# A change to a kernel

A Trainium2 kernel in Tile. Each change is traced through the code before it is run; then its result is given, and at the end why.

## The inputs

From the reference program:

~~~python
D_MODEL = 2048
BATCH = 1
SEQ = 256
DEPTH = 1
CHUNK = 64
CONV_WIDTH = 1024
CONV_K = 3
SGU_WIDTH = 1024
SGU_HEADS = 8
SGU_HEAD_DIM = SGU_WIDTH // SGU_HEADS
SGU_BLOCK = 128
N_BRANCH = 2
IN_COLS = 3 * CONV_WIDTH + 2 * SGU_WIDTH + N_BRANCH * D_MODEL
N_GROUPS = 4
EXPERTS_PER_GROUP = 4
N_EXPERTS = N_GROUPS * EXPERTS_PER_GROUP
TOP_K_INNER = 2
D_EXPERT = D_MODEL // 4
EPS = 1e-6
kernel_name = 'hybrid_shortconv_sgu_hiermoe_block'
_drawn_inputs = setup_inputs
def setup_inputs(seed: int = 0) -> dict:
    key = jax.random.key(seed)
    ks = jax.random.split(key, 20)
    f32 = jnp.float32
    nrm = lambda k, shape, scale: jax.random.normal(k, shape, f32) * scale
    L = DEPTH
    return {
        'x': jax.random.normal(ks[0], (BATCH, SEQ, D_MODEL), f32),
        'norm_mix_g': 1.0 + nrm(ks[1], (L, D_MODEL), 0.02),
        'w_in': nrm(ks[2], (L, D_MODEL, IN_COLS), D_MODEL ** -0.5),
        'conv_w': nrm(ks[3], (L, CONV_K, CONV_WIDTH), CONV_K ** -0.5),
        'sgu_ln_g': 1.0 + nrm(ks[4], (L, SGU_WIDTH), 0.02),
        'sgu_ln_b': nrm(ks[5], (L, SGU_WIDTH), 0.02),
        'sgu_w_s': nrm(ks[6], (L, SGU_HEADS, SGU_BLOCK, SGU_BLOCK), SGU_BLOCK ** -0.5),
        'sgu_b_s': 1.0 + nrm(ks[7], (L, SGU_HEADS, SGU_BLOCK), 0.02),
        'w_up_conv': nrm(ks[8], (L, CONV_WIDTH, D_MODEL), CONV_WIDTH ** -0.5),
        'w_up_sgu': nrm(ks[9], (L, SGU_WIDTH, D_MODEL), SGU_WIDTH ** -0.5),
        'w_out': nrm(ks[10], (L, D_MODEL, D_MODEL), D_MODEL ** -0.5),
        'norm_ffn_g': 1.0 + nrm(ks[11], (L, D_MODEL), 0.02),
        'w_router_group': nrm(ks[12], (L, D_MODEL, N_GROUPS), D_MODEL ** -0.5),
        'b_router_group': nrm(ks[13], (L, N_GROUPS), 0.01),
        'w_router_expert': nrm(ks[14], (L, D_MODEL, N_EXPERTS), D_MODEL ** -0.5),
        'b_router_expert': nrm(ks[15], (L, N_EXPERTS), 0.01),
        'w_exp_gate': nrm(ks[16], (L, N_EXPERTS, D_MODEL, D_EXPERT), D_MODEL ** -0.5),
        'w_exp_up': nrm(ks[17], (L, N_EXPERTS, D_MODEL, D_EXPERT), D_MODEL ** -0.5),
        'w_exp_down': nrm(ks[18], (L, N_EXPERTS, D_EXPERT, D_MODEL), D_EXPERT ** -0.5),
        'norm_final_g': 1.0 + nrm(ks[19], (D_MODEL,), 0.02),
    }
def setup_inputs(seed=0):
    import zlib
    import numpy as np
    out = dict(_drawn_inputs(seed))
    spreads = {}
    factors = {'sgu_ln_g': 8.0,
     'sgu_ln_b': 8.0,
     'sgu_b_s': 5.62,
     'norm_ffn_g': 3.001,
     'b_router_group': 8.0,
     'b_router_expert': 8.0,
     'norm_final_g': 2.91}
    for name, (base, spread) in spreads.items():
        noise = np.random.default_rng([zlib.crc32(name.encode()), seed]).standard_normal(out[name].shape)
        drawn = base * np.exp(spread * noise) if base else spread * noise
        out[name] = __import__('jax').numpy.asarray(drawn.astype(out[name].dtype))
    for name, factor in factors.items():
        out[name] = (out[name] * factor).astype(out[name].dtype)
    return out
~~~

## The kernel

This version passes the check below.

~~~python
from contextlib import ExitStack
import concourse.bass as bass
import concourse.tile as tile
from concourse import mybir
from concourse._compat import with_exitstack
from concourse.masks import make_identity
F32 = mybir.dt.float32
F32R = mybir.dt.float32r
I32 = mybir.dt.int32
AF = mybir.ActivationFunctionType
ALU = mybir.AluOpType
AX = mybir.AxisListType
P = 128
D = 2048
KD = D // P
NT = 2
S = NT * P
CW = 1024
SW = 1024
HEADS = 8
NG = 4
EPG = 4
NE = NG * EPG
DE = 512
SLOT = 64
CH = 512
EPS = 1e-6
@with_exitstack
def hybrid_block_kernel(
    ctx: ExitStack,
    tc: tile.TileContext,
    x, norm_mix_g, w_in, conv_w, sgu_ln_g, sgu_ln_b, sgu_w_s, sgu_b_s,
    w_up_conv, w_up_sgu, w_out, norm_ffn_g, w_rg, b_rg, w_re, b_re,
    w_gate, w_up, w_down, norm_final_g, out,
):
    nc = tc.nc
    PSUM = bass.MemoryType.PSUM
    pool = ctx.enter_context(tc.tile_pool(name="sb", bufs=1))
    ps = ctx.enter_context(tc.tile_pool(name="ps", bufs=2, space=PSUM))
    def t8(shape, dt, tag, bufs, name):
        return pool.tile(shape, dt, tag=tag, bufs=bufs, name=name)
    NRAW, NHI, NLO, NX8, NY8, NM4 = 6, 3, 3, 6, 4, 7
    BUFS = {"raw": NRAW, "x8": NX8, "y8": NY8}
    def raw_tile(tag="raw"):
        return t8([P, 4, CH], F32, tag, BUFS[tag], "raw")
    def x8(shape, dt, name):
        return t8(shape, dt, "x8", NX8, name)
    def y8(shape, dt, name):
        return t8(shape, dt, "y8", NY8, name)
    def m4(shape, dt, name):
        return t8(list(shape), dt, "m4", NM4, name)
    def k2(shape, dt, name):
        return t8(list(shape), dt, "k2", 2, name)
    def k1(shape, dt, name):
        return t8(list(shape), dt, "k1", 2, name)
    def acc():
        return ps.tile([P, CH], F32, tag="acc", bufs=4, name="acc")
    def tp():
        return ps.tile([P, CH], F32, tag="tp", bufs=2, name="tp")
    def tok():
        return ps.tile([P, CH], F32, tag="tok", bufs=2, name="tok")
    def f32(ap):
        return ap.bitcast(F32)
    prm = pool.tile([64, P], F32, name="prm")
    nc.scalar.dma_start(out=prm[0:16], in_=norm_mix_g[0].rearrange("(k p) -> k p", p=P))
    nc.scalar.dma_start(out=prm[16:40], in_=conv_w[0].rearrange("r (k p) -> (r k) p", p=P))
    nc.scalar.dma_start(out=prm[40:48], in_=sgu_b_s[0])
    nc.scalar.dma_start(out=prm[48:64], in_=norm_ffn_g[0].rearrange("(k p) -> k p", p=P))
    xr = x[0].rearrange("(t p) d -> t p d", p=P)
    h = [pool.tile([P, D], F32, name=f"h{t}") for t in range(NT)]
    win = w_in[0]
    VC = 3 * CW + SW
    first = [raw_tile() for _ in range(4)]
    rows = win[:, VC:VC + CH].rearrange("(q a p) c -> q p a c", q=4, p=P)
    def load_x(q):
        cs = slice(q * CH, (q + 1) * CH)
        for t in range(NT):
            nc.sync.dma_start(out=h[t][:, cs], in_=xr[t][:, cs])
    load_x(0)
    for j in range(4):
        nc.sync.dma_start(out=first[0][:, j], in_=rows[0][:, j])
    for q in range(1, 4):
        load_x(q)
        nc.sync.dma_start(out=first[q], in_=rows[q])
    ident = pool.tile([P, P], F32, name="ident")
    make_identity(nc, ident)
    fold = pool.tile([P, SLOT], F32, name="fold")
    nc.gpsimd.tensor_tensor(fold, ident[:, 0:SLOT], ident[:, SLOT:P], op=ALU.add)
    one = pool.tile([P, 1], F32, name="one")
    nc.gpsimd.memset(one, 1.0)
    ones = one.to_broadcast([P, P])
    before = pool.tile([P, P], F32R, name="before")
    beforef = k2([P, P], F32, "beforef")
    nc.gpsimd.affine_select(out=beforef, in_=ones, pattern=[[1, P]], base=0, channel_multiplier=-1,
                            compare_op=ALU.is_gt, fill=0.0)
    nc.vector.tensor_copy(before, beforef)
    oner = pool.tile([P, 1], F32R, name="oner")
    nc.vector.tensor_copy(oner, one)
    iota1 = pool.tile([P, SLOT], F32, name="iota1")
    nc.gpsimd.iota(iota1, pattern=[[1, SLOT]], base=1, channel_multiplier=0,
                   allow_small_or_imprecise_dtypes=True)
    lower = pool.tile([P, 4, 4], F32, name="lower")
    nc.gpsimd.affine_select(out=lower, in_=one.unsqueeze(2).to_broadcast([P, 4, 4]),
                            pattern=[[1, 4], [-1, 4]], base=0, channel_multiplier=0,
                            compare_op=ALU.is_gt, fill=0.0)
    mhalf = pool.tile([P, NT], F32, name="mhalf")
    nc.gpsimd.memset(mhalf, -0.5)
    warm = k1([P, NT], F32, "warm")
    nc.scalar.activation(warm, mhalf, AF.Gelu_apprx_tanh)
    pps = tp()
    nc.tensor.transpose(pps[:, 0:64], prm, ident[0:64, 0:64])
    pT = pool.tile([P, 64], F32, name="pT")
    nc.vector.tensor_copy(pT, pps[:, 0:64])
    g_mix, cw, bs, g_ffn = pT[:, 0:16], pT[:, 16:40], pT[:, 40:48], pT[:, 48:64]
    def split(rw):
        out_ = []
        for i in range(2):
            hi = t8([P, 2, CH], F32R, "hi", NHI, "whi")
            lo = t8([P, 2, CH], F32R, "lo", NLO, "wlo")
            half = rw[:, 2 * i:2 * i + 2]
            nc.scalar.activation(hi, half, AF.Copy)
            nc.vector.tensor_sub(lo, half, f32(hi))
            out_.append((hi, lo))
        return out_
    def load(src, tag="raw"):
        rw = raw_tile(tag=tag)
        nc.sync.dma_start(out=rw, in_=src)
        return rw
    def step(a, rw, lhs, i, nk):
        for n, (hi, lo) in enumerate(split(rw)):
            k0 = 4 * i + 2 * n
            for j in range(2):
                for t in range(NT):
                    lh, ll = lhs(k0 + j, t)
                    nc.tensor.matmul(a[t], lh, hi[:, j], start=(k0 + j == 0), stop=False)
                    nc.tensor.matmul(a[t], ll, hi[:, j], start=False, stop=False)
            for t in range(NT):
                for j in range(2):
                    nc.tensor.matmul(a[t], lhs(k0 + j, t)[0], lo[:, j], start=False, stop=(k0 + j == nk - 1))
    def strip(w, c0, lhs, nk):
        a = [acc() for _ in range(NT)]
        for i in range(nk // 4):
            step(a, load(w[i * CH:(i + 1) * CH, c0:c0 + CH].rearrange("(a p) c -> p a c", p=P)), lhs, i, nk)
        return a
    def of(tiles):
        def get(k, t):
            q = tiles[k // 4]
            return q[:, k % 4, 0, t * P:(t + 1) * P], q[:, k % 4, 1, t * P:(t + 1) * P]
        return get
    xT = [x8([P, 4, 2, S], F32R, f"xT{i}") for i in range(4)]
    x_of = of(xT)
    ssq1 = pool.tile([P, NT, 4], F32, name="ssq1")
    r1 = pool.tile([P, NT], F32, name="r1")
    v0 = [acc() for _ in range(NT)]
    def turn(q):
        for k in range(4 * q, 4 * q + 4):
            if k % 2 == 0:
                pt = tp() if k % 4 == 0 else tok()
            o = (k % 2) * S
            for t in range(NT):
                nc.tensor.transpose(pt[:, o + t * P:o + (t + 1) * P], h[t][:, k * P:(k + 1) * P], ident)
            hi, lo = xT[q][:, k % 4, 0, :], xT[q][:, k % 4, 1, :]
            nc.scalar.activation(hi, pt[:, o:o + S], AF.Copy, scale=g_mix[:, k:k + 1])
            nc.vector.scalar_tensor_tensor(lo, pt[:, o:o + S], g_mix[:, k:k + 1], f32(hi),
                                           op0=ALU.mult, op1=ALU.subtract)
    turn(0)
    for q in range(4):
        if q < 3:
            turn(q + 1)
        step(v0, first[q], x_of, q, KD)
        if q == 1:
            for c in range(4):
                for t in range(NT):
                    junk = k2([P, CH], F32, "junk")
                    nc.scalar.activation(junk, h[t][:, c * CH:(c + 1) * CH], AF.Square, accum_out=ssq1[:, t, c:c + 1])
    nc.vector.reduce_sum(r1, ssq1, axis=AX.X)
    def rsqrt_mean(dst, ssq, n):
        nc.vector.tensor_scalar(dst, ssq, 1.0 / n, EPS, op0=ALU.mult, op1=ALU.add)
        nc.gpsimd.tensor_tensor(dst, dst, mhalf[:, 0:dst.shape[1]], op=ALU.pow)
    rsqrt_mean(r1, r1, D)
    def split_to(dst, k, src):
        hi, lo = dst[k // 4][:, k % 4, 0, :], dst[k // 4][:, k % 4, 1, :]
        nc.scalar.activation(hi, src, AF.Copy)
        nc.vector.tensor_sub(lo, src, f32(hi))
    def yh_tile(name):
        return y8([P, 4, 2, S], F32R, name)
    ln_g = m4([P, SW], F32, "ln_g")
    nc.scalar.dma_start(out=ln_g, in_=sgu_ln_g[0].partition_broadcast(P))
    ln_b = m4([P, SW], F32, "ln_b")
    nc.scalar.dma_start(out=ln_b, in_=sgu_ln_b[0].partition_broadcast(P))
    wsT = m4([P, HEADS, P], F32, "wsT")
    wsr = m4([P, HEADS, P], F32, "wsr")
    nc.scalar.dma_start(out=wsr, in_=sgu_w_s[0].rearrange("h i j -> i h j"))
    for q in range(2):
        pt = tp()
        for j in range(4):
            nc.tensor.transpose(pt[:, j * P:(j + 1) * P], wsr[:, 4 * q + j, :], ident)
        nc.vector.tensor_copy(wsT[:, 4 * q:4 * q + 4, :], pt.rearrange("p (h i) -> p h i", h=4))
    nc.vector.memset(wsT[64:P, :, 0:64], 0.0)
    vt = y8([P, NT, SW], F32, "v")
    v = [vt[:, t] for t in range(NT)]
    for s in range(2):
        a = v0 if s == 0 else strip(win, VC + s * CH, x_of, KD)
        for t in range(NT):
            nc.scalar.activation(v[t][:, s * CH:(s + 1) * CH], a[t], AF.Gelu_apprx_tanh, scale=r1[:, t:t + 1])
    mv = pool.tile([P, NT, 2], F32, name="mv")
    rv = pool.tile([P, NT], F32, name="rv")
    for t in range(NT):
        st = pool.tile([P, 2, nc.vector.BN_STATS_DIM], F32, name=f"bn{t}")
        for s in range(2):
            nc.vector.bn_stats(out=st[:, s, :], in_=v[t][:, s * CH:(s + 1) * CH])
        nc.vector.bn_aggr(out=mv[:, t, :], in_=st)
    nc.vector.tensor_scalar_add(rv, mv[:, :, 1], EPS)
    nc.gpsimd.tensor_tensor(rv, rv, mhalf, op=ALU.pow)
    for t in range(NT):
        nc.vector.tensor_scalar(v[t], v[t], mv[:, t, 0:1], rv[:, t:t + 1], op0=ALU.subtract, op1=ALU.mult)
        nc.vector.tensor_mul(v[t], v[t], ln_g)
        nc.vector.tensor_add(v[t], v[t], ln_b)
    ut = y8([P, NT, SW], F32, "u")
    u = [ut[:, t] for t in range(NT)]
    for s in range(2):
        a = strip(win, VC - SW + s * CH, x_of, KD)
        for t in range(NT):
            nc.scalar.activation(u[t][:, s * CH:(s + 1) * CH], a[t], AF.Gelu_apprx_tanh, scale=r1[:, t:t + 1])
    z = []
    for s in range(2):
        zt = m4([P, NT, CH], F32, f"z{s}")
        a = strip(win, CW + s * CH, x_of, KD)
        for t in range(NT):
            nc.scalar.activation(zt[:, t, :], a[t], AF.Copy, scale=r1[:, t:t + 1])
        a = strip(win, 2 * CW + s * CH, x_of, KD)
        for t in range(NT):
            nc.vector.scalar_tensor_tensor(zt[:, t, :], a[t], r1[:, t:t + 1], zt[:, t, :],
                                           op0=ALU.mult, op1=ALU.mult)
        z.append(zt)
    for t in range(NT):
        for q in range(2):
            vm = tok()
            for j in range(4):
                hd = 4 * q + j
                nc.tensor.matmul(vm[:, j * P:(j + 1) * P], wsT[:, hd, :], v[t][:, hd * P:(hd + 1) * P],
                                 start=True, stop=True)
            for j in range(4):
                hd = 4 * q + j
                cs = slice(hd * P, (hd + 1) * P)
                nc.vector.scalar_tensor_tensor(u[t][:, cs], vm[:, j * P:(j + 1) * P], bs[:, hd:hd + 1],
                                               u[t][:, cs], op0=ALU.add, op1=ALU.mult)
    yB = [yh_tile(f"yB{i}") for i in range(2)]
    for k in range(8):
        if k % 2 == 0:
            pt = tp()
        o = (k % 2) * S
        for t in range(NT):
            nc.tensor.transpose(pt[:, o + t * P:o + (t + 1) * P], u[t][:, k * P:(k + 1) * P], ident)
        split_to(yB, k, pt[:, o:o + S])
    yA = [yh_tile(f"yA{i}") for i in range(2)]
    for s in range(2):
        a = strip(win, s * CH, x_of, KD)
        b = m4([P, NT, CH], F32, f"b{s}")
        for t in range(NT):
            nc.scalar.activation(b[:, t, :], a[t], AF.Copy, scale=r1[:, t:t + 1])
        for q in range(4):
            k = 4 * s + q
            pt = tp()
            for n, src in enumerate((z[s], b)):
                for t in range(NT):
                    nc.tensor.transpose(pt[:, n * S + t * P:n * S + (t + 1) * P],
                                        src[:, t, q * P:(q + 1) * P], ident)
            c = k1([P, S], F32, "conv")
            nc.scalar.activation(c, pt[:, 0:S], AF.Copy, scale=cw[:, 16 + k:17 + k])
            nc.vector.scalar_tensor_tensor(c[:, 1:S], pt[:, 0:S - 1], cw[:, 8 + k:9 + k], c[:, 1:S],
                                           op0=ALU.mult, op1=ALU.add)
            nc.vector.scalar_tensor_tensor(c[:, 2:S], pt[:, 0:S - 2], cw[:, k:k + 1], c[:, 2:S],
                                           op0=ALU.mult, op1=ALU.add)
            nc.vector.tensor_mul(c, c, pt[:, S:2 * S])
            split_to(yA, k, c)
    gc0 = 3 * CW + 2 * SW
    gf_bc = [m4([P, 1024], F32, f"gf{q}") for q in range(2)]
    wr = pool.tile([P, KD, NG + NE], F32, name="wr")
    rb = pool.tile([P, NG + NE], F32, name="rb")
    ssq2 = pool.tile([P, NT, 4], F32, name="ssq2")
    def gates(s):
        g = []
        for n in range(2):
            a = strip(win, gc0 + n * D + s * CH, x_of, KD)
            gt_ = m4([P, NT, CH], F32, f"gate{n}_{s}")
            for t in range(NT):
                nc.scalar.activation(gt_[:, t, :], a[t], AF.Sigmoid, scale=r1[:, t:t + 1])
            g.append(gt_)
        return g
    def merge(s, ga, gb):
        a = strip(w_up_conv[0], s * CH, of(yA), 8)
        for t in range(NT):
            nc.vector.tensor_mul(ga[:, t, :], ga[:, t, :], a[t])
        a = strip(w_up_sgu[0], s * CH, of(yB), 8)
        for t in range(NT):
            nc.vector.tensor_mul(gb[:, t, :], gb[:, t, :], a[t])
            nc.vector.tensor_add(ga[:, t, :], ga[:, t, :], gb[:, t, :])
        mT = x8([P, 4, 2, S], F32R, f"mT{s}")
        for q in range(4):
            if q % 2 == 0:
                pt = tp()
            o = (q % 2) * S
            for t in range(NT):
                nc.tensor.transpose(pt[:, o + t * P:o + (t + 1) * P], ga[:, t, q * P:(q + 1) * P], ident)
            split_to([mT], q, pt[:, o:o + S])
        return mT
    def out_rows(s, c, mT):
        cs = slice(c * CH, (c + 1) * CH)
        a = [acc() for _ in range(NT)]
        step(a, load(w_out[0, s * CH:(s + 1) * CH, cs].rearrange("(a p) c -> p a c", p=P)), of([mT]), 0, 4)
        for t in range(NT):
            nc.vector.tensor_add(h[t][:, cs], h[t][:, cs], a[t])
    def expert_side(c):
        cs = slice(c * CH, (c + 1) * CH)
        for q in range(2):
            pt = tp()
            for n in range(2):
                k = 4 * c + 2 * q + n
                for t in range(NT):
                    nc.tensor.transpose(pt[:, n * S + t * P:n * S + (t + 1) * P], h[t][:, k * P:(k + 1) * P], ident)
            hT = m4([P, 2, S], F32, "hT")
            if q:
                nc.vector.tensor_copy(hT.rearrange("p n s -> p (n s)"), pt)
            else:
                nc.scalar.copy(hT.rearrange("p n s -> p (n s)"), pt)
            for n in range(2):
                k = 4 * c + 2 * q + n
                nc.tensor.matmul(lg_ps[0:NG + NE, 0:S], wr[:, k, :], hT[:, n], start=(k == 0), stop=(k == KD - 1))
        for t in range(NT):
            jk = k2([P, CH], F32, "jk")
            nc.scalar.activation(jk, h[t][:, cs], AF.Square, accum_out=ssq2[:, t, c:c + 1])
        return hT
    def both_parts(c):
        for t in range(NT):
            hg = k2([P, CH], F32, "hg")
            nc.gpsimd.tensor_mul(hg, h[t][:, c * CH:(c + 1) * CH], gf_bc[c // 2][:, (c % 2) * CH:(c % 2 + 1) * CH])
            nc.scalar.activation(hgH[t][:, c * CH:(c + 1) * CH], hg, AF.Copy)
            nc.vector.tensor_sub(hgL[t][:, c * CH:(c + 1) * CH], hg, f32(hgH[t][:, c * CH:(c + 1) * CH]))
    NATIVE, NATIVE_OUT, AHEAD, WARM, ONV = 6, 1000, 2, 16, (1, 3)
    GAT, XAT = 2, 26
    tiles = []
    for g in range(NG):
        last = g == NG - 1
        old = [("down", g - 1, j, c) for c in range(4) for j in range(EPG)] if g else []
        own = [("down", g, j, c) for c in range(4) for j in range(2)]
        own += [("down", g, j, c) for j in (2, 3) for c in range(4)]
        for j in range(EPG):
            for i in range(4):
                for part in range(2):
                    tiles.append(("in", g, j, i, part))
                    if old and (last or part):
                        tiles.append(old.pop(0))
                    elif last and j > 1 and (j == 2 or part):
                        tiles.append(own.pop(0))
    tiles += own
    loaded = {}
    where = ["y8"] * 4 + ["x8"] + ["raw"] * 6 + ["x8"]
    ring = ["raw"] * 6 + ["x8"]
    while len(where) < len(tiles):
        if len(where) == XAT:
            ring = ["raw"] * 6
        ring.append(ring.pop(0))
        where.append(ring[-1])
    def fetch(n):
        if n in loaded:
            return
        kind, g, j, c = tiles[n][:4]
        e = g * EPG + j
        if kind == "in":
            src = (w_up if tiles[n][4] else w_gate)[0, e].rearrange("(a p) c -> p a c", p=P)[:, 4 * c:4 * c + 4, :]
        else:
            src = w_down[0, e].rearrange("(a p) c -> p a c", p=P)[:, :, c * CH:(c + 1) * CH]
        end = n == len(tiles) - 1
        rw = raw_tile(where[n])
        for a in range(0, 4, 2 if end else 4):
            b = a + (2 if end else 4)
            nc.sync.dma_start(out=rw[:, a:b], in_=src[:, a:b])
        loaded[n] = rw
    gs = gates(0)
    mT = merge(0, *gs)
    for s in range(1, 4):
        gs = gates(s)
        if s == 1:
            for q in range(2):
                nc.scalar.dma_start(out=gf_bc[q],
                                    in_=norm_ffn_g[0, q * 1024:(q + 1) * 1024].partition_broadcast(P))
            nc.scalar.dma_start(out=wr[:, :, 0:NG], in_=w_rg[0].rearrange("(k p) g -> p k g", p=P))
            nc.scalar.dma_start(out=wr[:, :, NG:], in_=w_re[0].rearrange("(k p) g -> p k g", p=P))
            nc.scalar.dma_start(out=rb[:, 0:NG], in_=b_rg[0].partition_broadcast(P))
            nc.scalar.dma_start(out=rb[:, NG:], in_=b_re[0].partition_broadcast(P))
            nc.vector.tensor_mul(wr, wr, g_ffn.unsqueeze(2).to_broadcast([P, KD, NG + NE]))
        if s < 3:
            for c in range(4):
                out_rows(s - 1, c, mT)
            mT = merge(s, *gs)
        else:
            fetch(0)
            fetch(1)
            m3 = merge(s, *gs)
            for c in range(4):
                out_rows(s - 1, c, mT)
                fetch(c + 2)
    lg_ps = tok()
    hgH = [x8([P, D], F32R, f"hgH{t}") for t in range(NT)]
    hgL = [x8([P, D], F32R, f"hgL{t}") for t in range(NT)]
    for c in range(4):
        out_rows(3, c, m3)
        fetch(6 + c)
        hT = expert_side(c)
        if c < 3:
            both_parts(c)
    fetch(10)
    fetch(11)
    sm = pool.tile
    ss = sm([P, NT], F32, name="ss")
    nc.vector.reduce_sum(ss, ssq2, axis=AX.X)
    rgt = sm([P, NT, NE, 2], F32, name="rgt")
    r2 = sm([P, NT], F32, name="r2")
    rsqrt_mean(r2, ss, D)
    lg = sm([P, NT, NG + NE], F32, name="lg")
    lgT = k1([P, S], F32, "lgT")
    nc.vector.tensor_copy(lgT[0:NG + NE], lg_ps[0:NG + NE, 0:S])
    pt = tp()
    for t in range(NT):
        nc.tensor.transpose(pt[:, t * 32:t * 32 + NG + NE], lgT[0:NG + NE, t * P:(t + 1) * P],
                            ident[0:NG + NE, 0:NG + NE])
    for t in range(NT):
        nc.vector.scalar_tensor_tensor(lg[:, t, :], pt[:, t * 32:t * 32 + NG + NE], r2[:, t:t + 1], rb,
                                       op0=ALU.mult, op1=ALU.add)
    NS = NT * (1 + NG)
    lv = lg.rearrange("p t (s e) -> p (t s) e", e=4)
    cmp = m4([P, NS, 4, 8], F32, "cmp")
    rk = sm([P, NS, 4], F32, name="rk")
    lj = lv.unsqueeze(2).to_broadcast([P, NS, 4, 4])
    li = lv.unsqueeze(3).to_broadcast([P, NS, 4, 4])
    nc.vector.tensor_tensor(cmp[:, :, :, 0:4], lj, li, op=ALU.is_gt)
    nc.vector.tensor_tensor(cmp[:, :, :, 4:8], lj, li, op=ALU.is_equal)
    nc.vector.tensor_mul(cmp[:, :, :, 4:8], cmp[:, :, :, 4:8], lower.unsqueeze(1).to_broadcast([P, NS, 4, 4]))
    nc.vector.reduce_sum(rk, cmp, axis=AX.X)
    mx = sm([P, NS], F32, name="mx")
    nc.vector.reduce_max(mx, lv, axis=AX.X)
    dd = sm([P, NS, 4], F32, name="dd")
    nc.vector.tensor_sub(dd, lv, mx.unsqueeze(2).to_broadcast([P, NS, 4]))
    ex = sm([P, NS, 4], F32, name="ex")
    exp_ins = nc.scalar.activation(ex, dd, AF.Exp)
    rk5 = rk.rearrange("p (t s) e -> p t s e", t=NT)
    ex5 = ex.rearrange("p (t s) e -> p t s e", t=NT)
    sel = sm([P, NT, NG, EPG], F32, name="sel")
    ohg = sm([P, NT, NG], F32, name="ohg")
    nc.vector.tensor_scalar(ohg, rk5[:, :, 0, :], 1.0, None, op0=ALU.is_lt)
    nc.vector.tensor_scalar(sel, rk5[:, :, 1:, :], 2.0, None, op0=ALU.is_lt)
    msk = sm([P, NT, NG, EPG], F32R, name="msk")
    nc.vector.tensor_mul(msk, sel, ohg.unsqueeze(3).to_broadcast([P, NT, NG, EPG]))
    mk = msk.rearrange("p t g e -> p t (g e)")
    pp = tp()
    nc.tensor.matmul(pp[:, 0:2 * NE], before, mk.rearrange("p t e -> p (t e)"), start=True, stop=False)
    nc.tensor.matmul(pp[:, NE:2 * NE], oner.to_broadcast([P, P]), mk[:, 0, :], start=False, stop=True)
    slot = sm([P, NT, NE], F32, name="slot")
    nc.vector.scalar_tensor_tensor(slot, pp[:, 0:2 * NE].rearrange("p (t e) -> p t e", t=NT), 1.0, f32(mk),
                                   op0=ALU.add, op1=ALU.mult)
    def one_hot(G, g, b0, b1):
        for t in range(NT):
            ins = nc.vector.tensor_tensor(
                G[:, t, :, b0:b1], iota1.unsqueeze(1).unsqueeze(1).to_broadcast([P, EPG, b1 - b0, SLOT]),
                slot[:, t, g * EPG:(g + 1) * EPG].unsqueeze(2).unsqueeze(3).to_broadcast([P, EPG, b1 - b0, SLOT]),
                op=ALU.is_equal)
        return ins
    G = m4([P, NT, EPG, 2, SLOT], F32R, "G0")
    table_ins = one_hot(G, 0, 0, 1)
    one_hot(G, 0, 1, 2)
    es = sm([P, NT, NG, EPG], F32, name="es")
    nc.vector.tensor_mul(es, ex5[:, :, 1:, :], sel)
    den = sm([P, NT, NG], F32, name="den")
    nc.vector.reduce_sum(den, es, axis=AX.X)
    zg = sm([P, NT], F32, name="zg")
    nc.vector.reduce_sum(zg, ex5[:, :, 0, :], axis=AX.X)
    nc.vector.tensor_mul(den, den, zg.unsqueeze(2).to_broadcast([P, NT, NG]))
    nc.vector.reciprocal(den, den)
    nc.vector.tensor_mul(den, den, ohg)
    rg4 = rgt.rearrange("p t (g e) w -> p t g e w", g=NG)
    for t in range(NT):
        nc.vector.tensor_mul(rg4[:, t, :, :, 1], es[:, t], den[:, t].unsqueeze(2).to_broadcast([P, NG, EPG]))
        nc.vector.tensor_copy(rgt[:, t, :, 0], r2[:, t:t + 1].to_broadcast([P, NE]))
    pp = tp()
    nc.tensor.matmul(pp[:, 0:NE], oner.to_broadcast([P, P]), mk[:, 0, :], start=True, stop=False)
    nc.tensor.matmul(pp[:, 0:NE], oner.to_broadcast([P, P]), mk[:, 1, :], start=False, stop=True)
    cnt = sm([P, 1], F32, name="cnt")
    nc.vector.reduce_max(cnt, pp[:, 0:NE], axis=AX.X)
    cnti = sm([P, 1], I32, name="cnti")
    nc.vector.tensor_copy(cnti, cnt)
    both_parts(3)
    idle = acc()
    for _ in range(WARM):
        nc.tensor.matmul(idle[:, 0:P], ident, hT[:, 0, 0:P], start=True, stop=True)
    def twice(G, t, j):
        return f32(G[:, t, j].rearrange("p b s -> p (b s)"))
    def scatter_table(G, g):
        ST = m4([P, EPG, NT, P], F32R, f"ST{g}")
        for q in range(2):
            pt = tp()
            for j in range(2):
                for t in range(NT):
                    nc.tensor.transpose(pt[:, (2 * j + t) * P:(2 * j + t + 1) * P], twice(G, t, 2 * q + j), ident)
            nc.scalar.copy(ST[:, 2 * q:2 * q + 2].rearrange("p e t c -> p (e t c)"), pt)
        pr = tp()
        for e in range(EPG):
            for t in range(NT):
                nc.tensor.matmul(pr[:, 2 * e:2 * e + 2], twice(G, t, e), rgt[:, t, g * EPG + e, :],
                                 start=(t == 0), stop=(t == NT - 1))
        rs = t8([P, EPG, 2], F32, "rs", 2, "rs")
        nc.vector.tensor_copy(rs, pr[:, 0:2 * EPG].rearrange("p (e w) -> p e w", w=2))
        return ST, rs
    def rows_tile():
        return y8([P, 4, EPG, 2, SLOT], F32R, "xg")
    def gather(G, xq, q, first=False):
        for a in range(4):
            k = 4 * q + a
            pt = tok() if first and a % 2 else tp()
            pv = pt.rearrange("p (b e s) -> p b e s", b=2, e=EPG)
            for b, src in enumerate((hgH, hgL)):
                for t in range(NT):
                    nc.tensor.matmul(pv[:, b], src[t][:, k * P:(k + 1) * P], G[:, t, :, 0, :],
                                     start=(t == 0), stop=(t == NT - 1))
            if a in ONV:
                nc.vector.tensor_copy(xq[:, a], pv.rearrange("p b e s -> p e b s"))
            else:
                nc.scalar.activation(xq[:, a], pv.rearrange("p b e s -> p e b s"), AF.Copy)
    def product(dst, lhs, w, k0, nk):
        for n, parts in enumerate(w):
            for i, part in enumerate(parts):
                for j in range(4 // len(w)):
                    k = k0 + 2 * n + j
                    lh = lhs(k) if len(parts) == 2 else f32(lhs(k))
                    nc.tensor.matmul(dst, lh, part[:, j, :], start=(k == 0 and i == 0),
                                     stop=(k == nk - 1 and i == len(parts) - 1))
    def of_rows(xg, j):
        return lambda k: xg[k // 4][:, k % 4, j % EPG].rearrange("p b s -> p (b s)")
    def of_hidden(hid, j):
        return lambda k: hid[:, j, k].rearrange("p b s -> p (b s)")
    def expert_hidden(pg, pu, rs, j, hid, bank):
        gu = m4([P, 2, DE], F32, "gu")
        nc.scalar.activation(gu[:, 0, :], pg, AF.Copy, scale=rs[:, j, 0:1])
        nc.scalar.activation(gu[:, 1, :], pu, AF.Copy, scale=rs[:, j, 0:1])
        pv = [bank() for _ in range(2)]
        for n in range(2):
            nc.tensor.matmul(pv[n][0:SLOT], fold, gu[:, n, :], start=True, stop=True)
        nc.scalar.activation(gu[0:SLOT, 0, :], pv[0][0:SLOT], AF.Silu)
        nc.vector.tensor_mul(gu[0:SLOT, 1, :], gu[0:SLOT, 0, :], pv[1][0:SLOT])
        pt = bank()
        for a in range(4):
            nc.tensor.transpose(pt[:, a * SLOT:(a + 1) * SLOT], gu[0:SLOT, 1, a * P:(a + 1) * P],
                                ident[0:SLOT, 0:SLOT])
        ph = pt[:, 0:4 * SLOT].rearrange("p (a s) -> p a s", a=4)
        nc.scalar.activation(hid[:, j, :, 0, :], ph, AF.Copy)
        nc.vector.tensor_sub(hid[:, j, :, 1, :], ph, f32(hid[:, j, :, 0, :]))
    def expert_out(w, g, cnk, j, hid, ST, rs, to, first, last):
        cs = slice(cnk * CH, (cnk + 1) * CH)
        py = acc()
        product(py, of_hidden(hid, j), w, 0, 4)
        yhl = m4([P, 2, CH], F32R, "yhl")
        nc.scalar.activation(yhl[:, 0, :], py, AF.Copy, scale=rs[:, j, 1:2])
        nc.vector.scalar_tensor_tensor(yhl[:, 1, :], py, rs[:, j, 1:2], f32(yhl[:, 0, :]),
                                       op0=ALU.mult, op1=ALU.subtract)
        for b in range(2):
            for t in range(NT):
                nc.tensor.matmul(to[t], ST[:, j, t, :], yhl[:, b, :], start=(first and b == 0), stop=(last and b == 1))
        if last:
            for t in range(NT):
                nc.vector.tensor_add(h[t][:, cs], h[t][:, cs], to[t])
    ssq3 = sm([P, NT, 4], F32, name="ssq3")
    r3 = sm([P, NT], F32, name="r3")
    ov = out[0].rearrange("(t p) d -> t p d", p=P)
    def final_gain():
        gfin = y8([P, D], F32, "gfin")
        nc.sync.dma_start(out=gfin, in_=norm_final_g.partition_broadcast(P))
        return gfin
    def squares(cnk):
        for t in range(NT):
            jk = k2([P, CH], F32, "jk")
            nc.scalar.activation(jk, h[t][:, cnk * CH:(cnk + 1) * CH], AF.Square, accum_out=ssq3[:, t, cnk:cnk + 1])
    def final_norm(gfin):
        os_ = [y8([P, D], F32, f"os{t}") for t in range(NT)]
        for q in range(3):
            qs = slice(q * CH, (q + 1) * CH)
            for t in range(NT):
                nc.gpsimd.tensor_mul(os_[t][:, qs], h[t][:, qs], gfin[:, qs])
        nc.vector.reduce_sum(r3, ssq3, axis=AX.X)
        rsqrt_mean(r3, r3, D)
        for q in range(4):
            qs = slice(q * CH, (q + 1) * CH)
            for t in range(NT):
                if q == 3:
                    nc.vector.scalar_tensor_tensor(os_[t][:, qs], h[t][:, qs], r3[:, t:t + 1], gfin[:, qs],
                                                   op0=ALU.mult, op1=ALU.mult)
                elif t:
                    nc.scalar.activation(os_[t][:, qs], os_[t][:, qs], AF.Copy, scale=r3[:, t:t + 1])
                else:
                    nc.vector.tensor_scalar(os_[t][:, qs], os_[t][:, qs], r3[:, t:t + 1], None, op0=ALU.mult)
                nc.sync.dma_start(out=ov[t][:, qs], in_=os_[t][:, qs])
    def beyond(e, r):
        G = k1([P, NT, SLOT], F32, "Gb")
        for t in range(NT):
            nc.vector.tensor_scalar(G[:, t], iota1, float(SLOT * r), slot[:, t, bass.ds(e, 1)],
                                    op0=ALU.add, op1=ALU.is_equal)
        pr = tp()
        for t in range(NT):
            nc.tensor.matmul(pr[0:SLOT, 0:2], G[:, t], rgt[:, t, bass.ds(e, 1), :].rearrange("p e w -> p (e w)"),
                             start=(t == 0), stop=(t == NT - 1))
        rs = t8([P, EPG, 2], F32, "rs", 2, "rsb")
        nc.vector.tensor_copy(rs[0:SLOT, 0, :], pr[0:SLOT, 0:2])
        ST = k2([P, NT, P], F32, "STb")
        pt = tp()
        for t in range(NT):
            nc.tensor.transpose(pt[0:SLOT, t * P:(t + 1) * P], G[:, t], ident)
        nc.vector.tensor_copy(ST[0:SLOT], pt[0:SLOT, 0:S].rearrange("p (t c) -> p t c", t=NT))
        xg = y8([P, KD, SLOT], F32, "xgb")
        for q in range(4):
            pt = tp()
            for j in range(4):
                ks = slice((4 * q + j) * P, (4 * q + j + 1) * P)
                for n, src in enumerate(hgH + hgL):
                    nc.tensor.matmul(pt[:, j * SLOT:(j + 1) * SLOT], f32(src[:, ks]), G[:, n % NT],
                                     start=(n == 0), stop=(n == 3))
            nc.vector.tensor_copy(xg[:, 4 * q:4 * q + 4], pt[:, 0:4 * SLOT].rearrange("p (a s) -> p a s", a=4))
        gu = m4([P, 2, DE], F32, "gub")
        for n, w in enumerate((w_gate, w_up)):
            a = acc()
            for i in range(4):
                rw = load(w[0, bass.ds(e, 1)].rearrange("o (a p) c -> p (o a) c", p=P)[:, 4 * i:4 * i + 4, :])
                for j in range(4):
                    k = 4 * i + j
                    nc.tensor.matmul(a[0:SLOT], xg[:, k], rw[:, j], start=(k == 0), stop=(k == KD - 1))
            nc.scalar.activation(gu[0:SLOT, n], a[0:SLOT], AF.Copy if n else AF.Silu, scale=rs[0:SLOT, 0, 0:1])
        nc.vector.tensor_mul(gu[0:SLOT, 0], gu[0:SLOT, 0], gu[0:SLOT, 1])
        pt = tp()
        for a in range(4):
            nc.tensor.transpose(pt[:, a * SLOT:(a + 1) * SLOT], gu[0:SLOT, 0, a * P:(a + 1) * P], ident[0:SLOT, 0:SLOT])
        hid = k1([P, 4, SLOT], F32, "hidb")
        nc.vector.tensor_copy(hid, pt[:, 0:4 * SLOT].rearrange("p (a s) -> p a s", a=4))
        for q in range(4):
            cs = slice(q * CH, (q + 1) * CH)
            rw = load(w_down[0, bass.ds(e, 1)].rearrange("o (a p) c -> p (o a) c", p=P)[:, :, cs])
            py = acc()
            for a in range(4):
                nc.tensor.matmul(py[0:SLOT], hid[:, a], rw[:, a], start=(a == 0), stop=(a == 3))
            yb = m4([P, CH], F32, "yb")
            nc.scalar.activation(yb[0:SLOT], py[0:SLOT], AF.Copy, scale=rs[0:SLOT, 0, 1:2])
            for t in range(NT):
                to = tok()
                nc.tensor.matmul(to, ST[0:SLOT, t], yb[0:SLOT], start=True, stop=True)
                nc.vector.tensor_add(h[t][:, cs], h[t][:, cs], to)
    xg = []
    ready = {}
    def prepare(n):
        fetch(n)
        kind, g, j, c = tiles[n][:4]
        if kind == "in":
            native = n >= 16 and (c * 2 + tiles[n][4] + 8 * j) % NATIVE == NATIVE - 1
        else:
            native = g == NG - 1 and (len(tiles) - 1 - n) % NATIVE_OUT == 0
        rw = loaded.pop(n)
        if native:
            ready[n] = [(rw,)]
        elif n in (1, 2):
            with tc.issue_after(exp_ins.ins), tc.issue_after(table_ins.ins):
                ready[n] = split(rw)
        else:
            ready[n] = split(rw)
    hids, sts, tos = {}, {}, {}
    upto = 0
    for n, tile_ in enumerate(tiles):
        while upto < min(n + 1 + AHEAD, len(tiles)):
            prepare(upto)
            upto += 1
        w = ready.pop(n)
        kind, g, j, c = tile_[:4]
        last = g == NG - 1
        if n == len(tiles) - GAT:
            gfin = final_gain()
        if kind == "in":
            if (j, c, tile_[4]) == (0, 0, 0):
                if g:
                    xg, xn = xn, []
                else:
                    xn = []
            if (j, tile_[4]) == (0, 0):
                if g == 0:
                    for q in range(len(xg), min(c + 2, 4)):
                        xg.append(rows_tile())
                        gather(G, xg[q], q, True)
                if c == 3:
                    sts[g] = scatter_table(G, g)
                    if not last:
                        G = m4([P, NT, EPG, 2, SLOT], F32R, f"G{g + 1}")
                        one_hot(G, g + 1, 0, 2)
            if (c, tile_[4]) == (0, 0):
                pgu = acc(), acc()
            product(pgu[tile_[4]], of_rows(xg, j), w, 4 * c, KD)
            if tile_[4]:
                if j == EPG - 1 and not last:
                    xn.append(rows_tile())
                    gather(G, xn[c], c)
                if c == 3:
                    if j == 0:
                        hids[g] = x8([P, EPG, 4, 2, SLOT], F32R, f"hid{g}")
                    expert_hidden(*pgu, sts[g][1], j, hids[g], tp)
        elif not last:
            if j == 0:
                tos[g] = [tok() for _ in range(NT)]
            expert_out(w, g, c, j, hids[g], *sts[g], tos[g], j == 0, j == EPG - 1)
        else:
            if j != 1:
                tos[g] = [tok() for _ in range(NT)]
            expert_out(w, g, c, j, hids[g], *sts[g], tos[g], j != 1, j != 0)
            if j == EPG - 1:
                squares(c)
    final_norm(gfin)
    most = nc.values_load(cnti[0:1, 0:1], min_val=0, max_val=S)
    with tc.If(most > SLOT):
        with tc.For_i(0, NE, 1) as e:
            for r in range(1, S // SLOT):
                beyond(e, r)
        for cnk in range(4):
            squares(cnk)
        final_norm(gfin)
_INS = ['x', 'norm_mix_g', 'w_in', 'conv_w', 'sgu_ln_g', 'sgu_ln_b', 'sgu_w_s', 'sgu_b_s',
        'w_up_conv', 'w_up_sgu', 'w_out', 'norm_ffn_g', 'w_router_group', 'b_router_group',
        'w_router_expert', 'b_router_expert', 'w_exp_gate', 'w_exp_up', 'w_exp_down', 'norm_final_g']
_OUTS = [((1, 256, 2048), 'float32')]
def kernel(**inputs):
    import numpy as _np
    import concourse.bacc as _bacc
    import concourse.tile as _tile
    from concourse import mybir as _mybir
    from concourse.bass_utils import run_bass_kernel_spmd as _run
    nc = _bacc.Bacc("TRN2", target_bir_lowering=False, num_devices=1)
    arrays, args = {}, []
    for name in _INS:
        a = _np.ascontiguousarray(inputs[name])
        arrays[f"in_{name}_dram"] = a
        args.append(nc.dram_tensor(f"in_{name}_dram", a.shape, _mybir.dt.from_np(a.dtype), kind="ExternalInput").ap())
    for i, (shape, dtype) in enumerate(_OUTS):
        dt = _mybir.dt.from_np(_np.dtype(dtype))
        args.append(nc.dram_tensor(f"out_{i}_dram", shape, dt, kind="ExternalOutput").ap())
    with _tile.TileContext(nc) as tc:
        hybrid_block_kernel(tc, *args)
    r = _run(nc, [arrays], core_ids=[0])
    got = tuple(r.results[0][f"out_{i}_dram"] for i in range(len(_OUTS)))
    return got[0]
~~~

## The check

Each version is built for the chip and then run in the instruction-level simulator with its race detector on. The run must end, and the outputs must be finite and agree with the reference within bounds. A version can fail by a data race, a semaphore race, a deadlock, NaN or inf, wrong values, a read of memory that it has not written, or a refusal by the build. The simulator fills memory that was never written with NaN and refuses most reads of bytes that still belong to an earlier tile. Tile gives a tile its slot at its first write; tiles of one tag take their slots in the order in which the code first writes them, while other ready work may be reordered; a deadlock over slots is found when the kernel is built.

## Change 1, to the kernel above

~~~diff
--- before.py
+++ after.py
@@ -338,7 +338,7 @@
             nc.scalar.activation(hgH[t][:, c * CH:(c + 1) * CH], hg, AF.Copy)
             nc.vector.tensor_sub(hgL[t][:, c * CH:(c + 1) * CH], hg, f32(hgH[t][:, c * CH:(c + 1) * CH]))
     NATIVE, NATIVE_OUT, AHEAD, WARM, ONV = 6, 1000, 2, 16, (1, 3)
-    GAT, XAT = 2, 26
+    GAT, XAT = 2, 60
     tiles = []
     for g in range(NG):
         last = g == NG - 1
@@ -355,7 +355,7 @@
                         tiles.append(own.pop(0))
     tiles += own
     loaded = {}
-    where = ["y8"] * 4 + ["x8"] + ["raw"] * 6 + ["x8"]
+    where = ["y8"] * 4 + ["raw"] * 6 + ["x8"] * 2
     ring = ["raw"] * 6 + ["x8"]
     while len(where) < len(tiles):
         if len(where) == XAT:
@@ -400,17 +400,17 @@
             m3 = merge(s, *gs)
             for c in range(4):
                 out_rows(s - 1, c, mT)
-                fetch(c + 2)
+                fetch((2, 3, 10, 4)[c])
     lg_ps = tok()
     hgH = [x8([P, D], F32R, f"hgH{t}") for t in range(NT)]
     hgL = [x8([P, D], F32R, f"hgL{t}") for t in range(NT)]
     for c in range(4):
         out_rows(3, c, m3)
-        fetch(6 + c)
+        fetch(5 + c)
         hT = expert_side(c)
         if c < 3:
             both_parts(c)
-    fetch(10)
+    fetch(9)
     fetch(11)
     sm = pool.tile
     ss = sm([P, NT], F32, name="ss")
@@ -542,18 +542,17 @@
         gu = m4([P, 2, DE], F32, "gu")
         nc.scalar.activation(gu[:, 0, :], pg, AF.Copy, scale=rs[:, j, 0:1])
         nc.scalar.activation(gu[:, 1, :], pu, AF.Copy, scale=rs[:, j, 0:1])
-        pv = [bank() for _ in range(2)]
+        pt = bank()
         for n in range(2):
-            nc.tensor.matmul(pv[n][0:SLOT], fold, gu[:, n, :], start=True, stop=True)
-        nc.scalar.activation(gu[0:SLOT, 0, :], pv[0][0:SLOT], AF.Silu)
-        nc.vector.tensor_mul(gu[0:SLOT, 1, :], gu[0:SLOT, 0, :], pv[1][0:SLOT])
-        pt = bank()
-        for a in range(4):
-            nc.tensor.transpose(pt[:, a * SLOT:(a + 1) * SLOT], gu[0:SLOT, 1, a * P:(a + 1) * P],
-                                ident[0:SLOT, 0:SLOT])
-        ph = pt[:, 0:4 * SLOT].rearrange("p (a s) -> p a s", a=4)
-        nc.scalar.activation(hid[:, j, :, 0, :], ph, AF.Copy)
-        nc.vector.tensor_sub(hid[:, j, :, 1, :], ph, f32(hid[:, j, :, 0, :]))
+            for a in range(4):
+                nc.tensor.matmul(pt[:, (4 * n + a) * SLOT:(4 * n + a + 1) * SLOT], gu[:, n, a * P:(a + 1) * P], fold,
+                                 start=True, stop=True)
+        ht = k1([P, 4, SLOT], F32, "ht")
+        ph = pt.rearrange("p (n a s) -> p n a s", n=2, a=4)
+        nc.scalar.activation(ht, ph[:, 0], AF.Silu)
+        nc.vector.tensor_mul(ht, ht, ph[:, 1])
+        nc.scalar.activation(hid[:, j, :, 0, :], ht, AF.Copy)
+        nc.vector.tensor_sub(hid[:, j, :, 1, :], ht, f32(hid[:, j, :, 0, :]))
     def expert_out(w, g, cnk, j, hid, ST, rs, to, first, last):
         cs = slice(cnk * CH, (cnk + 1) * CH)
         py = acc()
~~~

### Trace

1. The hunks in order.
   - `XAT` goes from 26 to 60. This is the index in `where` at which the ring drops its "x8" entry.
   - `where` now starts with y8 for 0-3, raw for 4-9 and x8 for 10 and 11. Before, 4 and 11 were x8 and 5-10 were raw.
   - Fetches in the s == 3 loop: 2, 3, 10, 4 instead of 2, 3, 4, 5.
   - Fetches in the next loop: 5-8 instead of 6-9, then 9 and 11.
   - `expert_hidden`: three `bank()` tiles become one `pt` (tag tp). The fold becomes eight matmuls with `gu` as lhsT. A new tile `ht` (tag k1) is added, and the transposes go.

2. Early fetch order. The tag sequence of the fetches was y8, y8, x8 (4), raw (5) after the first two y8 tiles; then raw 6-9, raw 10, x8 11. It is now y8, y8, x8 (10), raw (4); then raw 5-8, raw 9, x8 11. The sequence of tags is identical, and each index 0-11 is fetched once, because `if n in loaded: return` guards repeats. What differs is that x8 tile 10 lives until `split` reads it in `prepare(10)`, where x8 tile 4 died at `prepare(4)`.

3. Does tile 10 block `hid0`? x8 has `NX8` = 6 slots. After fetch 11 they hold hgH0, hgH1, hgL0, hgL1, tile 10 and tile 11. `hids[0]` is created when j = 0, c = 3, part 1, which is n = 7. The `while upto < min(n + 1 + AHEAD, ...)` loop has by then prepared 0-9. So `hid0`'s first write waits for the split of tile 10, traced at n = 8. That split needs hi/lo slots, released by products of tiles up to 9, which read `xg` and not `hid0`. The tp bank of `expert_hidden` is released by `tensor_mul(ht, ht, ph[:, 1])`, also before `hid0`. The wait is satisfiable if the split goes ahead of the hid0 write, as ready work may. It costs time and closes no cycle.

4. `expert_hidden` operands. lhsT is `gu[:, n, a*P:(a+1)*P]`, 128 x 128; rhs is `fold`, 128 x 64; the output is 128 x 64 at columns (4n+a)*64, the last ending at 512, one bank. Each matmul is alone with start and stop, so the PSUM page of the Trainium skill applies: `first_mm` clears bits over the bank but not data, and no group accumulates across calls. The result is the folded hidden row block already transposed, index (n, a, s), matching `"p (n a s) -> p n a s"`. `tensor_mul` has one PSUM input. `ht` is 4*64*4 = 1024 bytes, equal to `conv` at 256*4, so k1 does not grow. `ht` is written by Silu before the multiply and both hid writes read it afterwards. Values hold.

5. The ring with `XAT` = 60. `where` has length 12 when the loop starts and `ring` is six raw then x8. Each trip rotates and appends `ring[-1]`: indices 12-17 get raw, 18 gets x8, 19-24 raw, 25 x8. Before, at length 26 the ring became raw only, so 18 and 25 were the last x8 entries. Now 32, 39, 46 and 53 are x8 as well; at 60 the ring becomes raw only.

6. Which tiles are these? Group 0 has 4*4*2 = 32 tiles, 0-31. Group 1 has `old` with 16 down tiles of group 0, one after each part 1, so 48 tiles, 32-79, in triples (in, in, down). Offset of 46 is 14, and 14 % 3 = 2, so tile 46 is a down tile, the fifth: ("down", 0, 0, 1). The last down of group 0 is tile 79. `hid1` is made at j = 0, c = 3, part 1: 32 + 9 + 1 = 42.

7. x8 holders in code order after tile 11: hid0 (n = 7), tile 18, tile 25, tile 32, tile 39, hid1 (n = 42), tile 46 (fetched in `prepare(46)` at n = 44), tile 53.
   - The four hg tiles: `gather` reads them for later groups, and `beyond` reads `hgH + hgL` at the end, so they keep four slots to the end.
   - hid0 keeps one from n = 7 until the last `expert_out` of group 0, at tile 79.
   - The sixth slot serves 18, 25, 32 and 39 in turn, each released after its split; hid1 then takes it. hid1 is read by the group 1 down tiles, all after 79.
   All six are held when tile 46 comes to its first write.

8. Can anything free a slot for tile 46 before its own use? The earliest release is hid0, after `product(py, of_hidden(hid, j), w, 0, 4)` for tile 79 (and the earlier downs). Does that product need tile 46? Yes, twice. The `split(rw)` of tile 46 writes hi and lo tiles with three slots each; tiles of a tag are first written in code order, so the hi tiles of 47 to 79 come after those of 46. Also, the tok pair for c = 1 must get tile 46's contribution (`first` is j == 0) before `last` adds it to `h` and frees the two tok slots that c = 2 and c = 3 need. So tile 79 waits for tile 46, tile 46's DMA waits for hid0's slot, and hid0 waits for tile 79.

9. Could reordering break the circle? Each link is a slot or data dependency or the fixed order of first writes within a tag, so no choice among ready instructions helps. Could 46 be native and skip the split? For down tiles `native` requires `g == NG - 1`; g is 0 here. Tile 46 has no earlier fetch either: the explicit fetches end at 11. In the earlier code tile 46 was raw, and raw tiles are released by their own splits, so no hid was involved.

10. Weighing. The fold rewrite and the fetch permutation close. The larger `XAT` lets x8 weight tiles appear while four hg tiles and two hid tiles already fill x8's six slots, and tile 46 closes a cycle on every schedule. A slot cycle is found at the build, so the forecast is a deadlock before any simulated value exists.

Verdict before the run: it deadlocks (chance of passing: 3 in 100).

### Result

The version deadlocked.

~~~text
DeadlockException: Deadlock detected!
Tile raw_5584 (needed by I-5585, InstDMACopy from kernel.py::378) is waiting for a slot of tag 'x8' of pool 'sb' (bufs=6); all of that tag's slots are held by hgH0_4088, hgH1_4089, hgL0_4090, hgL1_4091, hid0_4730, hid1_5538.
Tile raw_5762 (needed by I-5763, InstDMACopy from kernel.py::378) is waiting for a slot of tag 'raw' (without tag= or offset=, a tile's tag is its name) of pool 'sb' (bufs=6); all of that tag's slots are held by raw_5604, raw_5642, raw_5660, raw_5674, raw_5700, raw_5736.
If the tiles on a line above must be live at the same time, raise bufs= for their tag or give some of them another tag.
  line 745, in kernel: with _tile.TileContext(nc) as tc:
~~~

## Trying a fix

Steps 7 and 8 found it. `raw_5584` is tile 46, first down tile on "x8" after `hid1_5538`; the four hg tiles, `hid0_4730` and `hid1_5538` hold all 6 slots. The line for tag 'raw' follows from the stalled splits. `XAT` must end the x8 share by 46.

~~~diff
--- before.py
+++ after.py
@@ -339,5 +339,5 @@
             nc.vector.tensor_sub(hgL[t][:, c * CH:(c + 1) * CH], hg, f32(hgH[t][:, c * CH:(c + 1) * CH]))
     NATIVE, NATIVE_OUT, AHEAD, WARM, ONV = 6, 1000, 2, 16, (1, 3)
-    GAT, XAT = 2, 60
+    GAT, XAT = 2, 46
     tiles = []
     for g in range(NG):
~~~

At length 46 the ring turns raw only, so tiles 46 and 53 no longer ask for x8, while 32 and 39 keep it. Tile 39 is native and is freed by its own product, before `hid1` is written at n = 42; `hid2` can take the slot of `hid0` after tile 79. No space total changes. The remaining risk is a value or read fault in the rewritten `expert_hidden`, which the build's deadlock would have hidden; its shapes and indices agree, so a pass is likely. Chance of passing: 90 in 100.

The patched version passed the check.

The pass confirms that ending the x8 share at 46 removes the cycle, and that the fold rewrite and the new fetch order hold beside it; no run tested those hunks alone, and the patched version was not run on a chip. The patch cures the fault. It gives up x8 slots for tiles 46 and 53 and keeps them for 32 and 39. A larger `NX8` is another way out, if the space allows a seventh slot.

## Why change 1 failed

The deciding rule comes from the check's text: Tile gives a tile its slot at its first write, and tiles of one tag are first written in code order. So a tile that waits for a slot holds back the later tiles of its tag. A weight tile whose split cannot run also holds back the later splits, because their hi and lo tiles are first written after its own.

Before the change, the switch to a raw-only ring at length 26 kept every weight tile fetched after `hid1` out of x8.

On a chip. The build stops while the instructions are being ordered, so no program exists and nothing reaches a chip.

The trace in hindsight. Steps 5 to 8 decided it. Two false statements do not affect the result. Step 7, "each released after its split": tile 39 is ("in", 1, 0, 2, 1), 2*2 + 1 = 5 and 5 % 6 = 5, so it is native, is not split, and is released by its product at n = 39, still before `hid1` at 42. Step 9, "raw tiles are released by their own splits": native raw tiles are likewise released by their product. The patched version keeps the transposing fold of step 4 and the fetch order of step 3 and passed, so both conclusions agree with the run.

To carry over. When a change extends how long a rotating tag list reaches into a pool shared with long-lived tiles, list at each new index the tiles already holding that tag, and check whether the earliest release depends on the new tile.
